# A change to a kernel

A Trainium2 kernel in raw Bass. Each change is traced through the code before it is run; then its result is given, and at the end why.

## The inputs

From the reference program:

~~~python
D_MODEL = 1024
BATCH = 1
SEQ = 256
DEPTH = 2
HEAD_DIM = 64
N_RET = 6
N_NSA = 6
N_KV = 2
HPG = N_NSA // N_KV
N_GM = 4
GM_DIM = 64
RET_W = N_RET * HEAD_DIM
NSA_W = N_NSA * HEAD_DIM
GM_W = N_GM * GM_DIM
MIX_W = RET_W + NSA_W + GM_W
RET_CHUNK = 128
CMP_LEN = 32
CMP_STRIDE = 16
SEL_BLOCK = 64
N_SEL = 16
WINDOW = 512
Q_BLOCK = 128
GM_CHUNK = 128
N_BUCKETS = 32
MAX_DISTANCE = 128
ROPE_THETA = 10000.0
D_FF = -(-8 * D_MODEL // (3 * 256)) * 256
SPLIT_SIZES = (RET_W, RET_W, RET_W, RET_W, NSA_W, 3 * 2 * N_KV * HEAD_DIM, 3 * N_NSA, 2 * GM_W)
IN_W = sum(SPLIT_SIZES)
EPS = 1e-6
BIG = 1e9
NEG = -1e30
N_EVEN = (DEPTH + 1) // 2
N_ODD = DEPTH // 2
HGRN_DIM = D_MODEL // 2
HGRN_HEAD_DIM = 128
HGRN_HEADS = HGRN_DIM // HGRN_HEAD_DIM
HGRN_CHUNK = 64
S5_DIM = D_MODEL - HGRN_DIM
S5_GROUP = 16
S5_GROUPS = S5_DIM // S5_GROUP
S5_STATE = 64
S5_DT_MIN = 1e-3
S5_DT_MAX = 1e-1
EVEN_IN = 4 * HGRN_DIM + S5_DIM
MLA_HEADS = 8
MLA_Q_RANK = 384
MLA_KV_RANK = 256
CONV_W = 3
def setup_inputs(seed=0):
    out = dict(first_inputs(seed))
    for name, value in second_inputs(seed + 1).items():
        if name != "x":
            out[name + "_2"] = value
    return out
def setup_inputs(seed=0):
    import zlib
    import numpy as np
    out = dict(_drawn_inputs(seed))
    spreads = {}
    factors = {'nsa_q_gain': 8.0,
     'nsa_k_gain': 8.0,
     'gm_b': 5.1,
     'norm_mix_g_2': 3.899,
     'norm_ffn_g_2': 3.883,
     'final_norm_g_2': 8.285,
     'hgrn_norm_g_2': 8.0,
     's5_a_re_2': 64.0,
     's5_a_im_2': 47.624,
     's5_log_dt_2': 50.2,
     's5_b_re_2': 64.0,
     's5_b_im_2': 64.0,
     's5_c_re_2': 64.0,
     's5_c_im_2': 64.0,
     's5_b_glu_2': 25.153,
     'mla_q_norm_g_2': 8.0,
     'mla_kv_norm_g_2': 8.0,
     'ffn_conv_b_2': 5.701}
    for name, (base, spread) in spreads.items():
        noise = np.random.default_rng([zlib.crc32(name.encode()), seed]).standard_normal(out[name].shape)
        drawn = base * np.exp(spread * noise) if base else spread * noise
        out[name] = __import__('jax').numpy.asarray(drawn.astype(out[name].dtype))
    for name, factor in factors.items():
        out[name] = (out[name] * factor).astype(out[name].dtype)
    return out
~~~

## The kernel

This version passes the check below. Parts that the changes do not touch are left out, as marked.

~~~python
from contextlib import ExitStack
import numpy as np
import concourse.bass as bass
from concourse import mybir
F32 = mybir.dt.float32
F32R = mybir.dt.float32r
I32 = mybir.dt.int32
ALU = mybir.AluOpType
ACT = mybir.ActivationFunctionType
AX_X = mybir.AxisListType.X
P = 128
T = 256
NT = T // P
D = 1024
KC = D // P
DEPTH = 2
HD = 64
NH = 6
HPG = 3
RET_W = NH * HD
IN_W = 3218
O_RQ, O_RK, O_RV, O_RG = 0, RET_W, 2 * RET_W, 3 * RET_W
O_NQ = 4 * RET_W
O_KV = O_NQ + RET_W
O_NG = O_KV + 768
O_GM = O_NG + 18
GM_W = 256
NCMP = 15
CMP_LEN, CMP_STRIDE = 32, 16
FF = 2816
FC = FF // P
FSTEP = 2
NSTEP = FC // FSTEP
LAG = 3
COLS = 512
EPS = 1e-6
NEG = -1e30
NBUCKET = 32
LINE = 512
HG = 4
HC = 64
NCH = T // HC
SD = 512
ST = 16
MH = 8
MQ, MKV, MR, MN, MV = 384, 256, 64, 128, 128
MQK = MN + MR
TWO_PI = 2.0 * np.pi
MAGIC = 12582912.0
CW1 = 6.28125
CW2 = float(np.float32(0.0019350051879882812))
CW3 = float(TWO_PI - CW1 - CW2)
PI_SAFE = 3.1415925
def shape_constants():
# ... lines 55 to 82 left out
    return {
        "const_ident": ident, "const_triu": triu, "const_tri64": tri64, "const_causal": causal,
        "const_rope": rope, "const_decay": decay, "const_onehot": onehot, "const_cmask": cmask,
        "const_gmask": gmask, "const_freq": np.tile(freq[None], (P, 1)),
    }
class Counts:
    def __init__(self):
        self.own, self.others = {}, {}
    def made(self, sem):
        self.own[sem.name] = self.own.get(sem.name, 0) + 1
        return self.own[sem.name]
    def next(self, sem, n=1):
        self.others[sem.name] = self.others.get(sem.name, 0) + n
        return self.others[sem.name]
class Banks:
    def __init__(self, tensor, full, free):
        self.t, self.full, self.free, self.at, self.n = tensor, full, free, {}, 0
    def turn(self):
        return self.free[self.n % len(self.free)], self.n // len(self.free)
    def fill(self, name):
        self.at[name] = self.n
        self.n += 1
        return self.bank(name)
    def bank(self, name):
        return self.t[:, self.at[name] % len(self.full), :]
    def fills(self, name):
        return self.full[self.at[name] % len(self.full)], 1
    def filled(self, name):
        return self.full[self.at[name] % len(self.full)], self.at[name] // len(self.full) + 1
    def frees(self, name):
        return self.free[self.at[name] % len(self.free)], 1
    def freed(self, name):
        return self.free[self.at[name] % len(self.free)], self.at[name] // len(self.free) + 1
class Weights:
    def __init__(self, raw, pairs, landed, low, manifest):
        self.raw, self.pairs, self.landed, self.low, self.manifest = raw, pairs, landed, low, manifest
        self.pieces = []
        self.split = []
        self.count = [0] * len(landed)
    def size(self, name):
        return self.manifest[name][0]
    def load(self, name):
        slot = len(self.pieces) % len(self.landed)
        self.count[slot] += 16 * len(self.manifest[name][1])
        self.pieces.append([name, slot, self.count[slot], None])
        return self.landed[slot], self.count[slot]
    def plain(self):
        name, slot = self.pieces[-1][:2]
        return self.raw[:, slot, 0:self.size(name)]
    def release(self, sem, value):
        self.pieces[-1][3] = (sem, value)
    def parts(self, name):
        self.load(name)
        self.split.append([len(self.pieces) - 1, None])
        self.release(self.low, len(self.split))
        return self.low, len(self.split)
    def pair(self, k=-1):
        k = k % len(self.split)
        n = self.size(self.pieces[self.split[k][0]][0])
        return [self.pairs[:, k % self.pairs.shape[1], h, 0:n] for h in range(2)]
    def used(self, sem, value):
        self.split[-1][1] = (sem, value)
    def source(self, k):
        name, slot = self.pieces[self.split[k][0]][:2]
        return self.raw[:, slot, 0:self.size(name)]
    def loaded(self, k):
        name, slot, value, _ = self.pieces[self.split[k][0]]
        return self.landed[slot], value
    def emptied(self, k):
        return self.split[k - self.pairs.shape[1]][1]
def build(nc, a, out):
    ctx = ExitStack()
    with ctx:
        def sb(name, shape, dt=F32):
            return ctx.enter_context(nc.sbuf_tensor(name, shape, dt))
        def sem(name):
            return ctx.enter_context(nc.semaphore(name))
        bias_line = nc.dram_tensor("bias_line", [NH, P, LINE], F32, kind="Internal")
        x = sb("x", [P, NT, D])
        rows = sb("rows", [P, NT, D])
        hTh = sb("hTh", [P, KC, T], F32R)
        hTl = sb("hTl", [P, KC, T], F32R)
        NRAW, NPAIR, PIECE = 3, 3, 2048
# ... lines 166 to 175 left out
        NVEC = 97
# ... lines 177 to 188 left out
        hidh = sb("hidh", [P, 4, T], F32R)
        hidl = sb("hidl", [P, 4, T], F32R)
        ARENA = 21888
        arena = sb("arena", [P, ARENA])
        class Carve:
            def __init__(self):
                self.at = 0
            def __call__(self, pattern=None, n=0, rows=P, **dims):
                v = arena[0:rows, self.at:self.at + n]
                self.at += n
                assert self.at <= ARENA, self.at
                return v.rearrange(pattern, **dims) if pattern else v
# ... lines 201 to 294 left out
        accum = ctx.enter_context(nc.psum_tensor("accum", [P, 4, COLS], F32))
        work = ctx.enter_context(nc.psum_tensor("work", [P, 4, COLS], F32))
        acc = Banks(accum, [sem(f"acc_full{i}") for i in range(4)], [sem(f"acc_free{i}") for i in range(4)])
        wk = Banks(work, [sem(f"work_full{i}") for i in range(4)], [sem(f"work_free{i}") for i in range(4)])
        man = {}
        def piece(name, w, n, pattern="p (c n) -> p c n", **dims):
            man[name] = (n, [(lambda s: s.rearrange(pattern, **dims), w)])
        def panel(name, w, k, cols):
            c0, c1_ = cols
            n, kc = c1_ - c0, k // P
            v = w[:, c0:c1_].rearrange("(c p) n -> p c n", p=P)
            per = min(kc, PIECE // n)
            for h in range(0, kc, per):
                piece((name, h // per), v[:, h:h + per, :], per * n, c=per)
        def ffn_panels(tag, w_in, w_out):
            wv = w_in.rearrange("(c p) n -> p c n", p=P)
            dv = w_out.rearrange("(c p) n -> p c n", p=P)
            for f in range(FC):
                man["gu", tag, f] = (PIECE, [
                    (lambda s, h=h: s.rearrange("p (c h n) -> p c h n", c=KC, h=2)[:, :, h, :],
                     wv[:, :, h * FF + f * P:h * FF + (f + 1) * P]) for h in range(2)])
            for j in range(NSTEP):
                piece(("dn", tag, j), dv[:, j * FSTEP:(j + 1) * FSTEP, :], PIECE, c=FSTEP)
        IN_COLS = [(c, min(c + COLS, IN_W)) for c in range(0, IN_W, COLS)]
        OUT_COLS = [(0, COLS), (COLS, D)]
# ... lines 320 to 337 left out
        ODD_COLS = [(0, 512), (512, 704)]
# ... lines 339 to 359 left out
        S = {n: sem(n) for n in names}
        W = Weights(wraw, wpair, [sem(f"raw_in{i}") for i in range(NRAW)], S["w_low"], man)
        VECTORS = []
        P1 = [(onehot, a["const_onehot"]), (relb[0:NBUCKET, :], a["rel_bias"])]
        TABLES = [(rope[:], a["const_rope"]),
                  (triu[:], a["const_triu"]), (tri64[:], a["const_tri64"]), (causal[:], a["const_causal"]), (cmask[:], a["const_cmask"]),
                  (gmask[:], a["const_gmask"]), (freq[:], a["const_freq"])]
        def vec(at, n, src, slot=0):
            (P1 if slot else VECTORS).append((vraw[at:at + n, slot, :], src))
# ... lines 369 to 400 left out
        def _(pe):
# ... lines 402 to 404 left out
            def turn_rows(n, src, blocks):
                for t in range(NT):
                    for q in range(blocks // 4):
                        pe.wait_ge(*wk.turn())
                        b = wk.fill(("T", n, t, q))
                        for k in range(4):
                            c = (4 * q + k) * P
                            i = tr(b[:, k * P:(k + 1) * P], src[:, t, c:c + P], ident[:])
                        i.then_inc(*wk.fills(("T", n, t, q)))
            def mm3(dst, still, move, start, stop):
                mm(dst, still[0], move[0], start=start, stop=False)
                mm(dst, still[0], move[1], start=False, stop=False)
                return mm(dst, still[1], move[0], start=False, stop=stop)
            def hT_at(c, tokens):
                return hTh[:, c, tokens], hTl[:, c, tokens]
            used = [0]
            def piece_used(i):
                i.then_inc(S["piece_used"], 1)
                used[0] += 1
                W.used(S["piece_used"], used[0])
            def rows_by(name, width):
                b = []
                for t in range(NT):
                    pe.wait_ge(*acc.turn())
                    b.append(acc.fill(name + (t,)))
                per = min(KC, PIECE // width)
                for u in range(KC // per):
                    pe.wait_ge(*W.parts((name, u)))
                    w = [m.rearrange("p (c n) -> p c n", c=per) for m in W.pair()]
                    for t in range(NT):
                        for k in range(per):
                            c = u * per + k
                            i = mm3(b[t][:, 0:width], hT_at(c, slice(t * P, (t + 1) * P)), [m[:, k, :] for m in w], c == 0, c == KC - 1)
                        if u == KC // per - 1:
                            i.then_inc(*acc.fills(name + (t,)))
                    if u < KC // per - 1:
                        piece_used(i)
                    else:
                        W.used(*acc.filled(name + (NT - 1,)))
            def hT_of(n):
                for t in range(NT):
                    pe.wait_ge(S["normed"], ln.next(S["normed"]))
                    for q in range(KC // 4):
                        pe.wait_ge(*wk.turn())
                        b = wk.fill(("T", n, t, q))
                        for k in range(4):
                            c = (4 * q + k) * P
                            i = mm(b[:, k * P:(k + 1) * P], x[:, t, c:c + P], diag[:, t, :], start=True, stop=True)
                        i.then_inc(*wk.fills(("T", n, t, q)))
                pe.wait_ge(S["hT_ready"], ln.next(S["hT_ready"], 4))
            def out_product(l):
                for g in range(2):
                    rows_by(("out", l, g), COLS)
            def ffn(n, tag):
                hT_of(n)
                y = []
                for q in range(4):
                    pe.wait_ge(*acc.turn())
                    y.append(acc.fill(("y", tag, q)))
                def gate_up(f):
                    pe.wait_ge(*wk.turn())
                    b = wk.fill(("gu", tag, f))
                    pe.wait_ge(*W.parts(("gu", tag, f)))
                    w = [m.rearrange("p (c h n) -> p c h n", c=KC, h=2) for m in W.pair()]
                    for h in range(2):
                        for c in range(KC):
                            i = mm3(b[:, h * T:(h + 1) * T], [m[:, c, h, :] for m in w], hT_at(c, slice(0, T)), c == 0, c == KC - 1)
                    i.then_inc(*wk.fills(("gu", tag, f)))
                    W.used(*wk.filled(("gu", tag, f)))
                def down(s):
                    pe.wait_ge(*W.parts(("dn", tag, s)))
                    w = [m.rearrange("p (c n) -> p c n", c=FSTEP) for m in W.pair()]
                    pe.wait_ge(S["hid_ready"], ln.next(S["hid_ready"], FSTEP))
                    for t in range(NT):
                        x_ = slice(t * P, (t + 1) * P)
                        for k in range(FSTEP):
                            f = FSTEP * s + k
                            for h in range(2):
                                i = mm3(y[2 * t + h], (hidh[:, f % 4, x_], hidl[:, f % 4, x_]), [m[:, k, h * COLS:(h + 1) * COLS] for m in w],
                                        f == 0, f == FC - 1)
                                if f == FC - 1:
                                    i.then_inc(*acc.fills(("y", tag, 2 * t + h)))
                    if s < NSTEP - 1:
                        i.then_inc(S["down_done"], 1)
                        W.used(S["down_done"], (NSTEP - 1) * tag + s + 1)
                    else:
                        W.used(*acc.filled(("y", tag, 3)))
                for s in range(NSTEP):
                    for f in range(FSTEP * s, FSTEP * s + FSTEP):
                        gate_up(f)
                    if s >= 1:
                        down(s - 1)
                down(NSTEP - 1)
            pe.wait_ge(S["ident_in"], 16)
            pe.wait_ge(S["vectors_in"], 16 * len(VECTORS))
            pe.wait_ge(*wk.turn())
            b = wk.fill(("vec", 0))
            tr(b[:, 0:NVEC], vraw[0:NVEC, 0, :], ident[0:NVEC, 0:NVEC]).then_inc(*wk.fills(("vec", 0)))
            def other_vectors():
                pe.wait_ge(S["params_in"], 16 * len(P1))
                pe.wait_ge(S["setup_ready"], ln.next(S["setup_ready"]))
                for k in (1, 2):
                    pe.wait_ge(*wk.turn())
                    b = wk.fill(("vec", k))
                    tr(b[:, 0:88], vraw[0:88, k, :], ident[0:88, 0:88]).then_inc(*wk.fills(("vec", k)))
                pe.wait_ge(*wk.turn())
                b = wk.fill(("pe",))
                tr(b[0:HD, 0:P], peraw, ident[:]).then_inc(*wk.fills(("pe",)))
                pe.wait_ge(*wk.turn())
                b = wk.fill(("line",))
                mm(b[0:NH, :], relb[:], onehot, start=True, stop=True).then_inc(*wk.fills(("line",)))
            for l in range(DEPTH):
                hT_of(("mix", l))
                if l == 0:
                    other_vectors()
                def in_panel(g):
                    rows_by(("in", l, g), IN_COLS[g][1] - IN_COLS[g][0])
                def ret_score(h):
                    pe.wait_ge(*wk.turn())
                    b = wk.fill(("rs", l, h))
                    r = slice(HD * (h % 2), HD * (h % 2) + HD)
                    mm(b[:, 0:T], kTr[r, h // 2, 0:P], qTr[r, h // 2, :], start=True, stop=True)
                    mm(b[:, T:T + P], kTr[r, h // 2, P:T], qTr[r, h // 2, P:T], start=True, stop=True).then_inc(*wk.fills(("rs", l, h)))
                for g in (3, 4, 5):
                    in_panel(g)
                pe.wait_ge(*acc.freed(("in", l, 4, NT - 1)))
                for j in range(2):
                    pe.wait_ge(*wk.turn())
                    b = wk.fill(("aT", l, j))
                    for g in range(2):
                        for t in range(NT):
# ... lines 536 to 628 left out
                for g in range(4):
                    i = mm(b[:, g * P:(g + 1) * P].rearrange("p (t n) -> p t n", t=NT), wsT[:, g, :],
                           vn[:, :, g * HD:(g + 1) * HD], start=True, stop=True)
                i.then_inc(*acc.fills(("gm", l)))
                steps = [(t, h) for t in range(NT) for h in range(NH)]
                banks = {}
                def score(n):
                    t, h = steps[n]
                    g, q = h // HPG, h % HPG
                    r = slice(HD * g, HD * g + HD)
                    K = P * (t + 1)
                    pe.wait_ge(*wk.turn())
                    b = wk.fill(("s", l, n))
                    for br in range(2):
                        i = mm(b[:, br * T:br * T + K], qTn[r, q, t * P:(t + 1) * P], kTn[r, br, 0:K], start=True, stop=True)
                    i.then_inc(*wk.fills(("s", l, n)))
                def turn_probs(n):
                    t, h = steps[n]
                    pe.wait_ge(S["probs_ready"], ln.next(S["probs_ready"]))
                    pe.wait_ge(*wk.turn())
                    b = wk.fill(("pT", l, n))
                    for br in range(2):
                        for k in range(t + 1):
                            c = (br * (t + 1) + k) * P
                            i = tr(b[:, c:c + P], probs[n % 4][:, br * T + k * P:br * T + (k + 1) * P], ident[:])
                    i.then_inc(*wk.fills(("pT", l, n)))
                def weigh(n):
                    t, h = steps[n]
                    if h == 0:
                        for br in range(3):
                            pe.wait_ge(*acc.turn())
                            banks[br] = acc.fill(("no", l, t, br))
                        if t == 0:
                            pe.wait_ge(*wk.freed(("pcT", l, 2)))
                    g = h // HPG
                    e = slice(h * HD, (h + 1) * HD)
                    i = mm(banks[0][:, e], pcT[0:NCMP, t * NH + h, :], kc[0:NCMP, P + g * HD:P + (g + 1) * HD], start=True, stop=True)
                    if h == NH - 1:
                        i.then_inc(*acc.fills(("no", l, t, 0)))
                    pe.wait_ge(*wk.freed(("pT", l, n)))
# ... lines 669 to 713 left out
            def even_panel(g):
# ... lines 715 to 717 left out
                for q in range(2):
                    pe.wait_ge(*acc.turn())
                    b = acc.fill(("even", g, q))
                    pe.wait_ge(*W.parts((("even", g), q)))
                    w = [m.rearrange("p (c n) -> p c n", c=KC) for m in W.pair()]
                    for k in range(2):
# ... lines 724 to 772 left out
            for q in range(5):
                if q < 4:
                    for k in range(4):
                        pe.wait_ge(*wk.turn())
                        j = wk.n % 4
                        b = wk.fill(("bu", q, j))
                        r = slice(32 * j, 32 * j + 32)
                        mm(b[:, 0:T], bbT[r, 0, q, :], uT[r, q, :], start=True, stop=True, tile_position=(32 * j, 0))
                        mm(b[:, T:2 * T], bbT[r, 1, q, :], uT[r, q, :], start=True, stop=True, tile_position=(32 * j, 0)).then_inc(*wk.fills(("bu", q, j)))
                if q == 2:
                    pe.wait_ge(S["mixed"], ln.next(S["mixed"]))
                    for t in range(NT):
                        pe.wait_ge(*wk.turn())
                        b = wk.fill(("eT", t))
                        for h in range(HG):
                            i = tr(b[:, h * P:(h + 1) * P], rows[:, t, h * P:(h + 1) * P], ident[:])
                        i.then_inc(*wk.fills(("eT", t)))
                if q:
                    cz, sz, cw, sw = turns[(q - 1) % 2]
                    pe.wait_ge(S["states_ready"], ln.next(S["states_ready"], 2 if q < 4 else 1))
                    if q == 4:
                        pe.wait_ge(S["last_turned"], 1)
                    pe.wait_ge(*acc.turn())
                    b = acc.fill(("sy", q - 1))
                    for j in range(4):
                        r = slice(32 * j, 32 * j + 32)
                        mm(b[r, 0:T], cT[:, 0, q - 1, r], cz[:, j, :], start=True, stop=False)
                        mm(b[r, 0:T], cT[:, 1, q - 1, r], sz[:, j, :], start=False, stop=False)
                        mm(b[r, 0:T], cT[:, 1, q - 1, r], cw[:, j, :], start=False, stop=False)
                        i = mm(b[r, 0:T], cT[:, 2, q - 1, r], sw[:, j, :], start=False, stop=True)
                    i.then_inc(*acc.fills(("sy", q - 1)))
            pe.wait_ge(*W.load(("glu", 0)))
            w = W.plain().rearrange("p (c n) -> p c n", c=4)
            b = []
            for o in range(4):
                pe.wait_ge(*wk.turn())
                b.append(wk.fill(("glu", o)))
            for c in range(4):
                pe.wait_ge(S["s5_z"], ln.next(S["s5_z"]))
                for o in range(4):
                    i = mm(b[o][:, 0:T], w[:, c, o * P:(o + 1) * P], zT[:, c, :], start=(c == 0), stop=(c == 3))
                    if c == 3:
# ... lines 815 to 877 left out
            pe.wait_ge(*wk.freed(("qrT", NT - 1)))
            for q in range(4):
                pe.wait_ge(*acc.freed(("qn", q)))
                pe.wait_ge(*acc.freed(("kn", q)))
                pe.wait_ge(*acc.freed(("v", q % 2, q // 2)))
            steps = [(t, h) for t in range(NT) for h in range(MH)]
            for n in range(len(steps) + LAG + 1):
                if n < len(steps):
                    t, h = steps[n]
                    K = P * (t + 1)
                    r = slice(HD * (h % 2), HD * (h % 2) + HD)
                    pe.wait_ge(*wk.turn())
                    b = wk.fill(("ms", n))
                    mm(b[:, 0:K], qnT[:, h, t * P:(t + 1) * P], knT[:, h, 0:K], start=True, stop=False)
                    mm(b[:, 0:K], qrT[r, h // 2, t * P:(t + 1) * P], krT[r, 0:K], start=False, stop=True).then_inc(*wk.fills(("ms", n)))
                if LAG <= n < len(steps) + LAG:
                    m = n - LAG
                    t, h = steps[m]
                    pe.wait_ge(S["m_norm"], ln.next(S["m_norm"]))
                    pe.wait_ge(*wk.turn())
                    b = wk.fill(("mpT", m))
                    for k in range(t + 1):
                        i = tr(b[:, k * P:(k + 1) * P], mp[:, m % 4, k * P:(k + 1) * P], ident[:])
                    i.then_inc(*wk.fills(("mpT", m)))
                if n > LAG:
                    m = n - LAG - 1
                    t, h = steps[m]
                    if h % 4 == 0:
                        pe.wait_ge(*acc.turn())
                        b2 = acc.fill(("mo", t, h // 4))
                    pe.wait_ge(*wk.freed(("mpT", m)))
                    for k in range(t + 1):
                        i = mm(b2[:, (h % 4) * P:(h % 4 + 1) * P], vt[:, k, h * MV:(h + 1) * MV], mpT[:, m % 4, k * P:(k + 1) * P],
                               start=(k == 0), stop=(k == t))
                    if h % 4 == 3:
                        i.then_inc(*acc.fills(("mo", t, h // 4)))
                    else:
                        i.then_inc(S["m_pv"], 1)
            for t in range(NT):
                for q in range(2):
# ... lines 918 to 921 left out
        def _(act):
            ln, own = Counts(), S["act_chain"]
            fn = nc.scalar.activation
            def norm(after):
                for t in range(NT):
                    act.wait_ge(*after(t))
                    fn(rows[:, t, :], x[:, t, :], ACT.Square, accum_out=ss[:, t:t + 1]).then_inc(S["norm_sums"], 1)
            highs = [0]
            def split_high(n):
                for k in range(highs[0], min(highs[0] + n, len(W.split))):
                    act.wait_ge(*W.loaded(k))
                    if k >= NPAIR:
                        act.wait_ge(*W.emptied(k))
                    fn(W.pair(k)[0], W.source(k), ACT.Copy).then_inc(S["w_high"], 1)
                    highs[0] = k + 1
            def hT_high(n, t, q):
                act.wait_ge(*wk.freed(("T", n, t, q)))
                fn(hTh[:, 4 * q:4 * q + 4, t * P:(t + 1) * P], stage[:, q, :].rearrange("p (k n) -> p k n", k=4), ACT.Copy).then_inc(S["hT_high"], 1)
            def normed_high(n):
                for t in range(NT):
                    for q in range(2):
                        hT_high(n, t, q)
                split_high(1)
            def mixed_high(l):
                for t in range(NT):
                    for q in range(2):
                        act.wait_ge(*wk.filled(("T", ("mixed", l), t, q)))
                        b = wk.bank(("T", ("mixed", l), t, q)).rearrange("p (k n) -> p k n", k=4)
                        fn(hTh[:, 4 * q:4 * q + 4, t * P:(t + 1) * P], b, ACT.Copy).then_inc(S["hT_high"], 1)
            def s5_steps(s):
                if s == 2:
# ... lines 953 to 965 left out
            def ffn(n, tag):
                normed_high(n)
                v = vecs[:, tag - 1, :] if tag >= 2 else None
                for s in range(NSTEP):
                    chunks = range(FSTEP * s, FSTEP * s + FSTEP)
                    if tag == DEPTH - 1:
                        s5_steps(s)
                    split_high(1)
                    for f in chunks:
                        act.wait_ge(*wk.filled(("gu", tag, f)))
                        b = wk.bank(("gu", tag, f))
                        if f >= 4:
                            act.wait_ge(S["hid_ready"], FC * tag + f - 3)
                        if tag < 2:
                            fn(sg[:, f % 4, :], b[:, 0:T], ACT.Silu).then_inc(S["act_silu"], 1)
                        else:
                            fn(sg[:, f % 4, :], b[:, 0:T], ACT.Identity, scale=v[:, 44 + f:45 + f], bias=v[:, 66 + f:67 + f]).then_inc(S["conv_in"], 1)
                    if tag >= 2:
                        for f in chunks:
                            act.wait_ge(S["conv_done"], ln.next(S["conv_done"]))
                            fn(sg[:, f % 4, :], sg[:, f % 4, :], ACT.Silu).then_inc(S["act_silu"], 1)
                    split_high(1)
                    for f in chunks:
                        act.wait_ge(*wk.freed(("gu", tag, f)))
                        if s >= 2:
                            act.wait_ge(S["down_done"], (NSTEP - 1) * tag + s - 1)
                        fn(hidh[:, f % 4, :], sg[:, f % 4, :], ACT.Copy).then_inc(S["hid_high"], 1)
                    if s:
                        split_high(1)
            act.dma_start(ident[:], a["const_ident"]).then_inc(S["ident_in"], 16)
            for dst, src in VECTORS:
                act.dma_start(dst, src, allow_slow_non_contiguous=True).then_inc(S["vectors_in"], 16)
            norm(lambda t: (S["x_in"], 16))
            for dst, src in P1:
                act.dma_start(dst, src, allow_slow_non_contiguous=True).then_inc(S["params_in"], 16)
            split_high(NPAIR - 1)
            def line_out():
                act.wait_ge(*wk.filled(("line",)))
                b = wk.bank(("line",))
                fn(line, b[0:NH, :], ACT.Copy).then_inc(*wk.frees(("line",)))
                act.wait_ge(*wk.freed(("line",)))
                act.dma_start(bias_line.ap(), line.unsqueeze(1).to_broadcast([NH, P, LINE])).then_inc(S["line_out"], 16)
                act.wait_ge(S["lb_arg"], ln.next(S["lb_arg"]))
                fn(lbt[:, 0:8], lbt[:, 0:8], ACT.Exp).then_inc(S["lb_exp"], 1)
            for l in range(DEPTH):
# ... lines 1011 to 1015 left out
                for n, g in enumerate((3, 4, 5, 0, 1, 2, 6)):
# ... lines 1017 to 1046 left out
                    if g == 2:
                        for t in range(NT):
                            for k, dst in enumerate((qTr, kTr)):
                                act.wait_ge(*wk.filled(("rT", l, t, k)))
                                b = wk.bank(("rT", l, t, k))
                                fn(dst[:, :, t * P:(t + 1) * P], b[:, 0:384].rearrange("p (b n) -> p b n", b=3), ACT.Copy).then_inc(*wk.frees(("rT", l, t, k)))
                split_high(1)
                act.wait_ge(*acc.freed(("in", l, 6, NT - 1)))
# ... lines 1055 to 1063 left out
                def exps(n):
                    t, h = n // NH, n % NH
                    K = P * (t + 1)
                    act.wait_ge(S["scores_ready"], ln.next(S["scores_ready"]))
                    for br in range(2):
                        s = probs[n % 4][:, br * T:br * T + K]
                        i = fn(s, s, ACT.Exp, bias=nmax[:, 2 * (n % 4) + br:2 * (n % 4) + br + 1], accum_out=lsum[:, t, h, 1 + br:2 + br])
                    i.then_inc(S["probs_ready"], 1)
                def probsT(n):
                    t = n // NH
                    w = 2 * (t + 1) * P
                    m = n - 3
                    if n >= 3 and m % NH < NH - 1:
                        act.wait_ge(S["pv_done"], (NH - 1) * (NT * l + m // NH) + m % NH + 1)
                    elif n >= 3:
                        act.wait_ge(*acc.filled(("no", l, m // NH, 2)))
                    act.wait_ge(*wk.filled(("pT", l, n)))
                    b = wk.bank(("pT", l, n))
                    fn(pT[:, n % 3, 0:w], b[:, 0:w], ACT.Copy).then_inc(*wk.frees(("pT", l, n)))
# ... lines 1083 to 1096 left out
                if l == DEPTH - 1:
                    act.wait_ge(S["mixed"], ln.next(S["mixed"], DEPTH))
                    for dst, src in P2:
                        act.dma_start(dst, src, allow_slow_non_contiguous=True).then_inc(S["s5_params_in"], 16)
                norm(lambda t: acc.freed(("out", l, 1, t)))
                ffn(("ffn", l), l)
            norm(lambda t: acc.freed(("y", 1, 2 * t + 1)))
            normed_high(("mix", 2))
            for n, g in enumerate((1, 0, 2, 3, 4)):
                split_high(1)
                for q in range(2):
# ... lines 1108 to 1111 left out
                    elif g in (0, 4):
                        dst = qTe if g == 0 else uT
                        fn(dst[:, 2 * q:2 * q + 2, :].rearrange("p h n -> p (h n)"), b, ACT.Copy).then_inc(*acc.frees(("even", g, q)))
                    else:
                        fn(eg[:, q, (g - 2) * 512:(g - 1) * 512], b, ACT.Copy).then_inc(*acc.frees(("even", g, q)))
# ... lines 1117 to 1135 left out
            for t in range(NT):
                act.wait_ge(*wk.freed(("eT", t)))
                fn(hTh[:, 0:4, t * P:(t + 1) * P], stage[:, t, :].rearrange("p (k n) -> p k n", k=4), ACT.Copy).then_inc(S["hT_high"], 1)
            for q in range(4):
                act.wait_ge(*acc.freed(("sy", q)))
                fn(zT[:, q, :], uT[:, q, :], ACT.Gelu_apprx_tanh).then_inc(S["s5_z"], 1)
            for o in range(4):
                act.wait_ge(*wk.filled(("glu", o)))
                fn(qTe[:, o, :], wk.bank(("glu", o))[:, 0:T], ACT.Tanh, scale=0.5, bias=small2[:, 8 + o:9 + o]).then_inc(*wk.frees(("glu", o)))
            for q in range(2):
                act.wait_ge(S["z_gated"], ln.next(S["z_gated"]))
                fn(hTh[:, 4 + 2 * q:6 + 2 * q, :], zT[:, 2 * q:2 * q + 2, :], ACT.Copy, scale=0.5).then_inc(S["hT_high"], 1)
            split_high(4)
            norm(lambda t: acc.freed(("out", 2, 1, t)))
# ... lines 1150 to 1185 left out
            for n in range(NT * MH + LAG):
                if n < NT * MH:
                    K = P * (n // MH + 1)
# ... lines 1189 to 1192 left out
                if n >= LAG:
                    m = n - LAG
                    K = P * (m // MH + 1)
# ... lines 1196 to 1205 left out
            for t in range(NT):
                for q in range(2):
                    act.wait_ge(*acc.filled(("mo", t, q)))
                    b = acc.bank(("mo", t, q)).rearrange("p (k n) -> p k n", k=4)
                    fn(hTh[:, 4 * q:4 * q + 4, t * P:(t + 1) * P], b, ACT.Copy).then_inc(S["hT_high"], 1)
            split_high(3)
            norm(lambda t: acc.freed(("out", 3, 1, t)))
# ... lines 1213 to 1215 left out
        def _(pool):
# ... lines 1217 to 1223 left out
            pool.wait_ge(S["setup_ready"], ln.made(S["setup_ready"]))
            def inverse_root(parts, c0, n, width, sem_):
                ts(rs[0:parts, c0:c0 + n], ss[0:parts, c0:c0 + n], 1.0 / width, EPS, ALU.mult, ALU.add).then_inc(own, 1)
                pool.wait_ge(own, ln.made(own))
                tt(rs[0:parts, c0:c0 + n], rs[0:parts, c0:c0 + n], mhalf[0:parts, 0:n], ALU.pow).then_inc(sem_, 1)
                pool.wait_ge(sem_, ln.made(sem_))
            def norm():
                for t in range(NT):
                    pool.wait_ge(S["norm_sums"], ln.next(S["norm_sums"]))
                    inverse_root(P, t, 1, D, S["norm_scale"])
            def heads(c0, n, width, parts=P):
                pool.wait_ge(S["head_sums"], ln.next(S["head_sums"]))
                inverse_root(parts, c0, n, width, S["head_scale"])
            def s5_tables():
                K = lambda k: prm[:, k, :]
# ... lines 1239 to 1297 left out
                def each(ap, n):
                    return ap.unsqueeze(2).to_broadcast([ap.shape[0], ST, n])
# ... lines 1300 to 1314 left out
                while n < T:
                    A, B = etmp[0][:, :, 0:n], etmp[1][:, :, 0:n]
# ... lines 1317 to 1350 left out
            for q in range(4):
                co, si = cosT[:, 4 * q:4 * q + 4, :], sinT[:, 4 * q:4 * q + 4, :]
                A, B, C, E_ = turns[q % 2]
# ... lines 1354 to 1369 left out
        def _(dve):
# ... lines 1371 to 1373 left out
            def over(ap, n):
                return ap.unsqueeze(len(ap.shape)).to_broadcast(list(ap.shape) + [n])
            def across(ap, at, n):
                s = list(ap.shape)
                return ap.unsqueeze(at).to_broadcast(s[:at] + [n] + s[at:])
            lows = [0]
            def split_low(n):
                for k in range(lows[0], min(lows[0] + n, len(W.split))):
                    dve.wait_ge(S["w_high"], k + 1)
                    hi, lo = W.pair(k)
                    tt(lo, W.source(k), hi, ALU.subtract).then_inc(S["w_low"], 1)
                    lows[0] = k + 1
            def into_hT(n, gain):
                def low(t, q):
                    c = (slice(None), slice(4 * q, 4 * q + 4), slice(t * P, (t + 1) * P))
                    dve.wait_ge(S["hT_high"], ln.next(S["hT_high"]))
                    tt(hTl[c], stage[:, q, :].rearrange("p (k n) -> p k n", k=4), hTh[c], ALU.subtract).then_inc(S["hT_ready"], 1)
                for t in range(NT):
                    dve.wait_ge(S["norm_scale"], ln.next(S["norm_scale"]))
                    ts(diag[:, t, :], ident[:], rs[:, t:t + 1], None, ALU.mult).then_inc(S["normed"], 1)
                for t in range(NT):
                    for q in range(2):
# ... lines 1396 to 1405 left out
            def mixed_low(l):
                for t in range(NT):
                    for q in range(2):
                        c = (slice(None), slice(4 * q, 4 * q + 4), slice(t * P, (t + 1) * P))
                        b = wk.bank(("T", ("mixed", l), t, q)).rearrange("p (k n) -> p k n", k=4)
                        dve.wait_ge(S["hT_high"], ln.next(S["hT_high"]))
                        tt(hTl[c], b, hTh[c], ALU.subtract).then_inc(*wk.frees(("T", ("mixed", l), t, q)))
            def add_out(tag):
                for t in range(NT):
                    for g in range(2):
                        name = "y", tag, 2 * t + g
                        dve.wait_ge(*acc.filled(name))
                        xs = x[:, t, g * COLS:(g + 1) * COLS]
                        tt(xs, xs, acc.bank(name), ALU.add).then_inc(*acc.frees(name))
            def add_mix(l, g):
                for t in range(NT):
                    dve.wait_ge(*acc.filled(("out", l, g, t)))
                    xs = x[:, t, g * COLS:(g + 1) * COLS]
                    tt(xs, xs, acc.bank(("out", l, g, t)), ALU.add).then_inc(*acc.frees(("out", l, g, t)))
            def ffn(n, tag, gain):
                into_hT(n, gain)
                w = vecs[:, tag - 1, :] if tag >= 2 else None
                for s in range(NSTEP):
                    chunks = range(FSTEP * s, FSTEP * s + FSTEP)
                    split_low(1)
                    if tag >= 2:
                        for f in chunks:
                            c, b = sg[:, f % 4, :], wk.bank(("gu", tag, f))
                            dve.wait_ge(S["conv_in"], ln.next(S["conv_in"]))
                            stt(c[:, 1:T], b[:, 0:T - 1], w[:, 22 + f:23 + f], c[:, 1:T], ALU.mult, ALU.add).then_inc(own, 1)
                            dve.wait_ge(own, ln.made(own))
                            stt(c[:, 2:T], b[:, 0:T - 2], w[:, f:f + 1], c[:, 2:T], ALU.mult, ALU.add).then_inc(S["conv_done"], 1)
                    for f in chunks:
                        b = wk.bank(("gu", tag, f))
                        dve.wait_ge(S["act_silu"], ln.next(S["act_silu"]))
                        tt(sg[:, f % 4, :], sg[:, f % 4, :], b[:, T:2 * T], ALU.mult).then_inc(*wk.frees(("gu", tag, f)))
                    split_low(1)
                    for f in chunks:
                        dve.wait_ge(S["hid_high"], ln.next(S["hid_high"]))
                        tt(hidl[:, f % 4, :], sg[:, f % 4, :], hidh[:, f % 4, :], ALU.subtract).then_inc(S["hid_ready"], 1)
                    if s:
                        split_low(1)
                add_out(tag)
            def rotate(src, cos, sin, heads, tmp):
                lo, hi = src[:, :, :, 0:32], src[:, :, :, 32:64]
                c, s = across(cos, 2, heads), across(sin, 2, heads)
                tmp = [tmp[k].rearrange("p (t h d) -> p t h d", t=NT, h=heads) for k in range(4)]
                for k, (p_, q_) in enumerate(((lo, c), (hi, s), (hi, c), (lo, s))):
                    tt(tmp[k], p_, q_, ALU.mult).then_inc(own, 1)
                    dve.wait_ge(own, ln.made(own))
                tt(lo, tmp[0], tmp[1], ALU.subtract).then_inc(own, 1)
                dve.wait_ge(own, ln.made(own))
                tt(hi, tmp[2], tmp[3], ALU.add).then_inc(own, 1)
                dve.wait_ge(own, ln.made(own))
            def combine(l, t):
                dve.wait_ge(S["probs_ready"], NT * NH * l + NH * (t + 1))
                v.reciprocal(lsum[:, t], lsum[:, t]).then_inc(own, 1)
                dve.wait_ge(own, ln.made(own))
# ... lines 1464 to 1466 left out
                for br in range(3):
# ... lines 1468 to 1472 left out
                    if br:
                        to = S["mixed"] if t and br == 2 else own
                        tt(dst, dst, o, ALU.add).then_inc(to, 1)
                        dve.wait_ge(to, ln.made(to))
            dve.wait_ge(S["ident_in"], 16)
# ... lines 1478 to 1480 left out
            def other_vectors():
                for k in (1, 2):
                    dve.wait_ge(*wk.filled(("vec", k)))
                    v.tensor_copy(vecs[:, k, 0:88], wk.bank(("vec", k))[:, 0:88]).then_inc(*wk.frees(("vec", k)))
                dve.wait_ge(*wk.filled(("pe",)))
                b = wk.bank(("pe",))
                v.tensor_copy(peT[:].rearrange("p j k -> p (j k)"), b[0:HD, 0:P]).then_inc(*wk.frees(("pe",)))
                dve.wait_ge(*wk.freed(("pe",)))
                l0, l1 = vecs[:, 0, V_LB:V_LB + 4], vecs[:, 0, V_LB + 4:V_LB + 8]
                tt(lbt[:, 8:12], l0, l1, ALU.max).then_inc(own, 1)
                dve.wait_ge(own, ln.made(own))
                tt(lbt[:, 0:4], l0, lbt[:, 8:12], ALU.subtract).then_inc(own, 1)
                dve.wait_ge(own, ln.made(own))
                tt(lbt[:, 4:8], l1, lbt[:, 8:12], ALU.subtract).then_inc(S["lb_arg"], 1)
                dve.wait_ge(S["lb_arg"], ln.made(S["lb_arg"]))
                dve.wait_ge(S["lb_exp"], ln.next(S["lb_exp"]))
                tt(lbt[:, 12:16], lbt[:, 0:4], lbt[:, 4:8], ALU.add).then_inc(own, 1)
                dve.wait_ge(own, ln.made(own))
                v.reciprocal(lbt[:, 12:16], lbt[:, 12:16]).then_inc(own, 1)
                dve.wait_ge(own, ln.made(own))
                tt(lbt[:, 8:12], lbt[:, 0:4], lbt[:, 12:16], ALU.mult).then_inc(own, 1)
                dve.wait_ge(own, ln.made(own))
                ts(lbt[:, 12:16], lbt[:, 8:12], -0.5, 0.5, ALU.mult, ALU.add).then_inc(own, 1)
                dve.wait_ge(own, ln.made(own))
                tt(lbt[:, 8:12], lbt[:, 8:12], lbt[:, 12:16], ALU.add).then_inc(own, 1)
                dve.wait_ge(own, ln.made(own))
            split_low(1)
            for l in range(DEPTH):
# ... lines 1509 to 1556 left out
                def decay_scores(heads_):
                    for h in heads_:
                        dve.wait_ge(*wk.filled(("rs", l, h)))
                        b = wk.bank(("rs", l, h))
                        if h >= 4:
                            dve.wait_ge(S["ret_mixed"], (NH - 1) * l + h - 3)
                        tt(sT[:, h % 4, 0:T], b[:, 0:T], decay[:, h, :], ALU.mult)
                        tt(sT[:, h % 4, T:T + P], b[:, T:T + P], decay[:, h, 0:P], ALU.mult).then_inc(*wk.frees(("rs", l, h)))
# ... lines 1565 to 1635 left out
                for n in range(NT * NH):
                    t, h = n // NH, n % NH
                    K = P * (t + 1)
# ... lines 1639 to 1644 left out
                    dve.wait_ge(*wk.freed(("s", l, n)))
                    v.tensor_reduce(nmax[:, 2 * (n % 4):2 * (n % 4) + 2], s, AX_X, ALU.max, negate=True).then_inc(S["scores_ready"], 1)
                    if n == 1:
                        dve.wait_ge(*acc.filled(("gm", l)))
# ... lines 1649 to 1682 left out
            for r in range(2):
                for key_, dst in (("bbT", bbT), ("cT", cT)):
                    dve.wait_ge(*wk.filled((key_, r)))
                    b = wk.bank((key_, r))
                    if key_ == "cT" and r == 0:
                        ts(cT[:, 2].rearrange("p i n -> p (i n)"), b, -1.0, None, ALU.mult).then_inc(own, 1)
                        dve.wait_ge(own, ln.made(own))
                    v.tensor_copy(dst[:, r].rearrange("p i n -> p (i n)"), b).then_inc(*wk.frees((key_, r)))
                    dve.wait_ge(*wk.freed((key_, r)))
            into_hT(("mix", 2), V_MIX2)
# ... lines 1693 to 1771 left out
            def s5_rows(q):
                dve.wait_ge(*acc.filled(("sy", q)))
                b = acc.bank(("sy", q))
                stt(uT[:, q, :], uT[:, q, :], vecs[:, 0, V_SD + q:V_SD + q + 1], b[:, 0:T], ALU.mult, ALU.add).then_inc(*acc.frees(("sy", q)))
            for q in range(4):
                co, si = cosT[:, 4 * q:4 * q + 4, :], sinT[:, 4 * q:4 * q + 4, :]
                A, B, C, E_ = turns[q % 2]
# ... lines 1779 to 1806 left out
                if q == 3:
                    for t in range(NT):
                        c = (slice(None), slice(0, 4), slice(t * P, (t + 1) * P))
                        dve.wait_ge(S["hT_high"], ln.next(S["hT_high"]))
                        tt(hTl[c], stage[:, t, :].rearrange("p (k n) -> p k n", k=4), hTh[c], ALU.subtract).then_inc(S["hT_ready"], 1)
                        dve.wait_ge(S["hT_ready"], ln.made(S["hT_ready"]))
            dve.wait_ge(S["scanned"], 8)
# ... lines 1814 to 1823 left out
            for q in range(2):
                h, c = slice(2 * q, 2 * q + 2), slice(4 + 2 * q, 6 + 2 * q)
                dve.wait_ge(S["hT_high"], ln.next(S["hT_high"]))
                stt(hTl[:, c, :], zT[:, h], 0.5, hTh[:, c, :], ALU.mult, ALU.subtract).then_inc(S["hT_ready"], 1)
                dve.wait_ge(S["hT_ready"], ln.made(S["hT_ready"]))
            split_low(3)
# ... lines 1830 to 1887 left out
            for n in range(NT * MH + 1):
                if n < NT * MH:
                    K = P * (n // MH + 1)
# ... lines 1891 to 1896 left out
                    dve.wait_ge(*wk.freed(("ms", n)))
                    v.tensor_reduce(mst[:, n:n + 1], s_, AX_X, ALU.max, negate=True).then_inc(S["m_scores"], 1)
                if n >= 1:
                    m = n - 1
                    K = P * (m // MH + 1)
                    dve.wait_ge(S["m_probs"], ln.next(S["m_probs"]))
                    v.reciprocal(mst[:, 32 + m:33 + m], mst[:, 16 + m:17 + m]).then_inc(own, 1)
                    dve.wait_ge(own, ln.made(own))
                    ts(mp[:, m % 4, 0:K], mp[:, m % 4, 0:K], mst[:, 32 + m:33 + m], None, ALU.mult).then_inc(S["m_norm"], 1)
                if n in (6, 8, 10):
                    split_low(1)
            for t in range(NT):
                for q in range(2):
                    c = (slice(None), slice(4 * q, 4 * q + 4), slice(t * P, (t + 1) * P))
                    b = acc.bank(("mo", t, q)).rearrange("p (k n) -> p k n", k=4)
                    dve.wait_ge(S["hT_high"], ln.next(S["hT_high"]))
                    tt(hTl[c], b, hTh[c], ALU.subtract).then_inc(*acc.frees(("mo", t, q)))
            split_low(2)
            add_mix(3, 0)
# ... lines 1916 to 1923 left out
        def _(sp):
            xv = a["x"].rearrange("b (t p) d -> p (b t) d", p=P)
            sp.dma_start(x[:], xv).then_inc(S["x_in"], 16)
            for k, (name, slot, _, _) in enumerate(W.pieces):
                if k == NRAW:
                    for dst, src in TABLES:
                        sp.dma_start(dst, src, allow_slow_non_contiguous=True).then_inc(S["tables_in"], 16)
                if k >= NRAW:
                    sp.wait_ge(*W.pieces[k - NRAW][3])
# ... lines 1933 to 1940 left out
_INS = """x attn_norm w_in w_out nsa_q_gain nsa_k_gain cmp_pe cmp_w1 cmp_w2 gm_ws gm_b ffn_norm w_gate_up w_down rel_bias
# ... lines 1942 to 1944 left out
def kernel(**inputs):
# ... lines 1946 to 1949 left out
    for name in _INS:
        v = np.ascontiguousarray(inputs[name])
        arrays["in_" + name] = v
        aps[name] = nc.dram_tensor("in_" + name, v.shape, mybir.dt.from_np(v.dtype), kind="ExternalInput").ap()
    for name, v in shape_constants().items():
        v = np.ascontiguousarray(v)
        arrays[name] = v
        aps[name] = nc.dram_tensor(name, v.shape, F32, kind="ExternalInput").ap()
    out = nc.dram_tensor("out", (1, T, D), F32, kind="ExternalOutput").ap()
# ... lines 1959 to 1962 left out
~~~

## The check

Each version is built for the chip and then run in the instruction-level simulator with its race detector on. The run must end, and the outputs must be finite and agree with the reference within bounds. A version can fail by a data race, a semaphore race, a deadlock, NaN or inf, wrong values, a read of memory that it has not written, or a refusal by the build. The simulator fills memory that was never written with NaN and refuses most reads of bytes that still belong to an earlier tile. The race detector takes semaphore waits and drains, with what follows from them, as order. Queue order serves between TensorE's matmuls and transposes, except in the row-tile case below; on another engine it does not order a compute instruction's write after an earlier compute instruction's read, whatever the distance. It also counts as data races, when nothing orders them, two engines on one PSUM bank and 32-partition quadrant, reads included; two matmuls from different row tiles of one tiling mode into one bank and quadrant; and two Pool instructions in which different Q7 cores both read or both write the same 16 partitions, the cores being counted from each operand's start partition. A wait on an engine's compute instruction covers its earlier compute instructions. Most reads of SBUF or PSUM bytes last written under another tensor's name are refused, padding included.

## Change 1, to the kernel above

~~~diff
--- before.py
+++ after.py
@@ -31,6 +31,7 @@
 FC = FF // P
 FSTEP = 2
 NSTEP = FC // FSTEP
+NORM_IDLE, SPLIT_IDLE, STEP_IDLE, MLA_IDLE, S5_IDLE = 14, 10, 4, 4, 12
 LAG = 3
 COLS = 512
 EPS = 1e-6
@@ -441,16 +442,25 @@
                         piece_used(i)
                     else:
                         W.used(*acc.filled(name + (NT - 1,)))
-            def hT_of(n):
-                for t in range(NT):
-                    pe.wait_ge(S["normed"], ln.next(S["normed"]))
+            def keep_warm(dst, parts, n):
+                for _ in range(n):
+                    mm(dst[:, 0:2 * T].rearrange("p (c n) -> p c n", c=2), parts[:, 0, 0:P], parts[:, 0:2, :], start=True, stop=True)
+            def hT_of(n, idle=True):
+                for t in range(NT):
                     for q in range(KC // 4):
                         pe.wait_ge(*wk.turn())
                         b = wk.fill(("T", n, t, q))
+                        if q == 0:
+                            if idle and t == 0:
+                                keep_warm(b, hidh, NORM_IDLE)
+                            pe.wait_ge(S["normed"], ln.next(S["normed"]))
                         for k in range(4):
                             c = (4 * q + k) * P
                             i = mm(b[:, k * P:(k + 1) * P], x[:, t, c:c + P], diag[:, t, :], start=True, stop=True)
                         i.then_inc(*wk.fills(("T", n, t, q)))
+                if idle:
+                    pe.wait_ge(*acc.turn())
+                    keep_warm(acc.t[:, acc.n % 4, :], hidh, SPLIT_IDLE)
                 pe.wait_ge(S["hT_ready"], ln.next(S["hT_ready"], 4))
             def out_product(l):
                 for g in range(2):
@@ -514,7 +524,7 @@
                 b = wk.fill(("line",))
                 mm(b[0:NH, :], relb[:], onehot, start=True, stop=True).then_inc(*wk.fills(("line",)))
             for l in range(DEPTH):
-                hT_of(("mix", l))
+                hT_of(("mix", l), idle=l > 0)
                 if l == 0:
                     other_vectors()
                 def in_panel(g):
@@ -644,9 +654,10 @@
                     i.then_inc(*wk.fills(("s", l, n)))
                 def turn_probs(n):
                     t, h = steps[n]
-                    pe.wait_ge(S["probs_ready"], ln.next(S["probs_ready"]))
                     pe.wait_ge(*wk.turn())
                     b = wk.fill(("pT", l, n))
+                    keep_warm(b, hTh, STEP_IDLE)
+                    pe.wait_ge(S["probs_ready"], ln.next(S["probs_ready"]))
                     for br in range(2):
                         for k in range(t + 1):
                             c = (br * (t + 1) + k) * P
@@ -789,11 +800,12 @@
                         i.then_inc(*wk.fills(("eT", t)))
                 if q:
                     cz, sz, cw, sw = turns[(q - 1) % 2]
+                    pe.wait_ge(*acc.turn())
+                    b = acc.fill(("sy", q - 1))
+                    keep_warm(b, hidh, S5_IDLE)
                     pe.wait_ge(S["states_ready"], ln.next(S["states_ready"], 2 if q < 4 else 1))
                     if q == 4:
                         pe.wait_ge(S["last_turned"], 1)
-                    pe.wait_ge(*acc.turn())
-                    b = acc.fill(("sy", q - 1))
                     for j in range(4):
                         r = slice(32 * j, 32 * j + 32)
                         mm(b[r, 0:T], cT[:, 0, q - 1, r], cz[:, j, :], start=True, stop=False)
@@ -893,9 +905,10 @@
                 if LAG <= n < len(steps) + LAG:
                     m = n - LAG
                     t, h = steps[m]
-                    pe.wait_ge(S["m_norm"], ln.next(S["m_norm"]))
                     pe.wait_ge(*wk.turn())
                     b = wk.fill(("mpT", m))
+                    keep_warm(b, hTh, MLA_IDLE)
+                    pe.wait_ge(S["m_norm"], ln.next(S["m_norm"]))
                     for k in range(t + 1):
                         i = tr(b[:, k * P:(k + 1) * P], mp[:, m % 4, k * P:(k + 1) * P], ident[:])
                     i.then_inc(*wk.fills(("mpT", m)))
~~~

### Trace

1. The hunks, in order.
 - Constants: five trip counts, 14, 10, 4, 4 and 12.
 - `keep_warm(dst, parts, n)`: n matmuls from `parts[:, 0, 0:P]` and `parts[:, 0:2, :]` into 512 columns of a PSUM bank, with no increment.
 - `hT_of(n, idle=True)`: the `normed` wait moves behind `wk.turn()` and `wk.fill` of q == 0. 14 matmuls on `hidh` go into the first work bank, and 10 more go into the next accum bank after an extra `acc.turn()`.
 - The layer loop: `idle=l > 0` for ("mix", l) only.
 - `turn_probs`: the `probs_ready` wait moves behind the fill, with 4 matmuls on `hTh`.
 - The S5 `sy` step: `acc.turn()` and the fill move ahead of `states_ready`, with 12 matmuls on `hidh`.
 - The MLA `mpT` step: the `m_norm` wait moves behind the fill, with 4 matmuls on `hTh`.

2. Shapes and engine rules for `keep_warm`. `hidh` is [128, 4, 256] and `hTh` is [128, 8, 256], both F32R. The stationary operand is [128, 128] and the moving operand is [128, 2, 256], so 512 columns. The output is `dst[:, 0:512]` seen as [128, 2, 256], which is 2048 bytes, one bank. The Trainium skill's PSUM page limits a matmul to one bank and 512 fp32 columns, so it fits exactly. `mm3` already multiplies F32R by F32R, and the `gm` matmul already writes a rearranged output. The helper `mm` is left out; its use here matches the printed calls. The operands are legal.

3. Do the warming results leak into what follows in the same bank? In `hT_of`, four matmuls with `start=True` then cover columns 0 to 511. In `turn_probs`, transposes cover 2 * (t + 1) * 128 columns, 256 at t = 0 and 512 at t = 1, and `probsT` reads exactly `b[:, 0:w]`. In the `sy` step, each quadrant `b[r, 0:T]` starts with `start=True` and `s5_rows` reads `b[:, 0:T]`. In `mpT`, K columns are rewritten. The skill's PSUM page says a first matmul clears the written-bits of the bank in its quadrants and overwrites, so the old sums do not survive in the columns read.

4. Do the moved waits make a cycle? In `hT_of`, the old order was normed, then turn; the new one is turn, then normed for each t. Both had to be met before any increment, and nothing printed between them signals. `normed` still counts one per t, NT = 2. The same exchange holds for `probs_ready`, `states_ready` and `m_norm`, so no wait became reachable only through itself.

5. The extra `acc.turn()` in `hT_of` does not advance `acc.n`. For ("ffn", 0) the bank four fills back is ("out", 0, 0, 0), freed by `add_mix`. ACT's `norm` already waits on `acc.freed(("out", l, 1, t))`, which that same DVE stream feeds. The following fill of `y` waits on the identical pair again, so the values agree and no hang arises.

6. Bank conflicts. Each `keep_warm` sits behind `wk.turn()` or `acc.turn()`, so the bank's last reader has incremented its free semaphore. No other engine enters before `fills`, which is attached to a later TensorE instruction. In the `sy` step both the warming and the real matmuls contract over all 128 rows, and the `bu` row tiles go to work banks, so no two row tiles meet in one bank here.

7. Reads of `hTh`. In `turn_probs`, the last printed writer is `hT_high`, which PE follows through `hT_ready`. The next is `mixed_high`, which waits on `wk.filled(("T", ("mixed", l), t, q))`, fills that need the mixed rows. In MLA, the next printed writer is the ACT copy of `mo`, after ACT's own loop. The loop's part for `mpT` is left out, lines 1196 to 1205, but waiting for `mo(1, 1)` is later than everything; for `mo(0, 0)` the order rests on that loop. With the `mpT` copy in it, `wk.filled(("mpT", 15))` covers the last warming.

8. Reads of `hidh`, write-after-read side. ACT writes it with `fn(hidh[:, f % 4, :], sg[:, f % 4, :], ACT.Copy)` after `act.wait_ge(*wk.freed(("gu", tag, f)))`. That freeing follows `gate_up(f)` on PE, which is after `hT_of`. So a warming read precedes the next overwriting by a chain of waits. The S5 reads likewise come before the later FFN.

9. Reads of `hidh`, read-after-write side: who writes it before the first read? The first call is `hT_of(("mix", 0), idle=False)`, which reads nothing of it. The second is inside `ffn` for layer 0: PE's `ffn(n, tag)` calls `hT_of(n)` with no second argument, so `idle` is True. At t = 0, q = 0 it runs `keep_warm(b, hidh, 14)`, which reads `hidh[:, 0, 0:128]` and `hidh[:, 0:2, :]`.

10. The printed writer of `hidh` is the copy in ACT's `ffn`. For tag 0, f = 0 it waits on `wk.freed(("gu", 0, 0))`, which needs `gate_up(0)` to have filled its bank. PE issues `gate_up(0)` only after `hT_of(("ffn", 0))` has returned. So the first write of chunk 0 follows the warming on every schedule; it cannot come early.

11. Could something else have filled it? `hidh` is its own tensor, `sb("hidh", [P, 4, T], F32R)`, beside the arena and not carved from it, so no other name could supply its bytes either. The diff adds no memset. Parts of the layer-0 mix and of Pool's opening are left out; no printed line there writes it. Every printed writer and reader belongs to the gate/up hidden state.

12. Middle trips for comparison: ("mix", 1), ("ffn", 1), ("mix", 2) and S5 all follow FFN 0, where all four chunks of `hidh` were written and PE waited on `hid_ready`, which DVE raises after `hid_high`. Those reads are sound. The guard `idle=l > 0` shields only the mix of layer 0, not its FFN.

13. Weighing. The waits, banks and shapes hold up. The remaining fault is the read of `hidh` by 14 matmuls in the FFN of layer 0, before its first write, certain on every order unless an unprinted line fills it. The forecast is that the simulator stops at that matmul, on operand bytes never written, rather than at a later NaN: the products would be overwritten in the bank before any engine reads it.

Verdict before the run: it reads memory that it has not written, or goes out of bounds (chance of passing: 12 in 100).

### Result

The version read memory that it had not written, or went out of bounds.

~~~text
RuntimeError: Attempt to read data for sbuf tensor hidh (id: 30) accessed memory that's uninitialized
~~~

## Trying a fix

Steps 9 to 11 found this: the message names `hidh`, first read by the `NORM_IDLE` matmuls of `hT_of(("ffn", 0))`. Chunks 0 and 1 need finite bytes before then; ACT's `Copy` from loaded `x` supplies them in F32R and keeps the layer-0 warming.

~~~diff
--- before.py
+++ after.py
@@ -1010,4 +1010,5 @@
                 act.dma_start(dst, src, allow_slow_non_contiguous=True).then_inc(S["vectors_in"], 16)
             norm(lambda t: (S["x_in"], 16))
+            fn(hidh[:, 0:2, :], x[:, 0, 0:2 * T].rearrange("p (c n) -> p c n", c=2), ACT.Copy)
             for dst, src in P1:
                 act.dma_start(dst, src, allow_slow_non_contiguous=True).then_inc(S["params_in"], 16)
~~~

The copy fills both chunks that `keep_warm` reads. ACT's later `hT_high` increments, followed by DVE's `hT_ready`, order it before PE's first warming, and ACT's own hidden-state write comes after the `gu` waits. `x` has landed through `x_in`, and no counter changes. The remaining risk is a second fault hidden by the first, most likely the MLA warming's read of `hTh`, whose order rests on left-out lines. Chance of passing: 84 in 100.

The patched version passed the check.

The run confirms that `hidh` was the only fault the check met: all five trip counts stay, and the `hTh` reads that the forecast doubted pass; the patched version was not run on a chip. The patch gives the read written bytes and keeps the whole change, for one more ScalarE copy with no new wait. The copied values reach no output, since the warming products are overwritten before they are read, so the copy serves the check's rule and mends no result. Passing `idle=tag > 0` in `ffn` would also serve, but it would drop the warming of the layer-0 FFN.

## Why change 1 failed

The rule is the check's: a plain matmul, such as those of `keep_warm`, may not read bytes that nothing has written, even where its product is thrown away. Before the change TensorE read the hidden state only in `down`, behind `hid_ready`.

On a chip the harm looks absent. The warmed work bank is rewritten by four 128-column `start=True` matmuls, and the accum bank by `y`, whose products start at f == 0. The Trainium skill's PSUM page says a first matmul overwrites (not run on a chip).

The trace in hindsight. Steps 9 and 10 decided it: the default `idle` in `ffn`, and a writer that waits on `gate_up(0)`. Step 13 counts only the 14 `NORM_IDLE` matmuls; the 10 `SPLIT_IDLE` matmuls of the same call also read `hidh` before its first write, and the same copy covers them. Step 11 rested partly on left-out lines, that nothing unprinted fills the tensor; the message settles that. The patched version keeps the moved waits of step 4 and ended without a hang. It also keeps `STEP_IDLE` and `MLA_IDLE` at 4 and `S5_IDLE` at 12, so step 7's reads of `hTh`, which leaned on the left-out loop body of the MLA part, and the S5 matmuls passed the race detector as well.

To carry over. When dummy matmuls are added to keep TensorE busy, find for each call, default arguments included, the first write of the operand they read; a first-layer guard on one caller does not cover the other.
